# A change to a kernel

A Trainium2 kernel in raw Bass. Each change is traced through the code before it is run; then its result is given, and at the end why.

## The inputs

From the reference program:

~~~python
D_MODEL = 1024
BATCH = 1
SEQ = 256
DEPTH = 2
D_FF = 2816
GDN_HEADS = 8
GDN_DK = 128
GDN_DV = 128
CONV_K = 4
CHUNK = 64
MLA_HEADS = 8
Q_LORA = 384
KV_LORA = 256
QK_NOPE = 128
QK_ROPE = 64
V_HEAD = 128
ROPE_THETA = 10000.0
Q_BLOCK = 128
EPS = 1e-6
N_MOD = 9
GDN_QK = GDN_HEADS * GDN_DK
GDN_V = GDN_HEADS * GDN_DV
GDN_CONV_C = 2 * GDN_QK + GDN_V
MLA_QK = QK_NOPE + QK_ROPE
IN_SIZES = (GDN_CONV_C, GDN_V, GDN_HEADS, GDN_HEADS, Q_LORA, KV_LORA, QK_ROPE, D_MODEL, D_MODEL)
N_IN = GDN_CONV_C + GDN_V + 2 * GDN_HEADS + Q_LORA + KV_LORA + QK_ROPE + 2 * D_MODEL
GRID_W = 64
CTX_LEN = 256
N_MIXERS = 3
SSD_D_INNER = 2 * D_MODEL
SSD_HEAD_DIM = 64
SSD_N_HEADS = SSD_D_INNER // SSD_HEAD_DIM
SSD_N_GROUPS = 4
SSD_D_STATE = 128
SSD_CONV_W = 5
SSD_CHUNK = 128
SSD_GN = SSD_N_GROUPS * SSD_D_STATE
SSD_CONV_DIM = SSD_D_INNER + 2 * SSD_GN
SSD_IN_DIM = SSD_D_INNER + SSD_CONV_DIM + 2 * SSD_N_HEADS
POOL_WINDOWS = (2, 4, 8, 16)
POOL_GROUPS = 4
HY_ORDER = 2
def setup_inputs(seed=0):
    out = dict(first_inputs(seed))
    for name, value in second_inputs(seed + 1).items():
        if name != "x":
            out[name + "_2"] = value
    return out
def setup_inputs(seed=0):
    import zlib
    import numpy as np
    out = dict(_drawn_inputs(seed))
    spreads = {}
    factors = {'ada_b': 2.724,
     'mla_q_lat_gain': 8.0,
     'mla_kv_lat_gain': 4.514,
     'mla_q_norm': 8.0,
     'mla_k_norm': 8.0,
     'ctx_2': 3.927,
     'c_ctx_2': 3.368,
     'ssd_conv_b_2': 8.0,
     'ssd_d_2': 6.351,
     'ssd_norm_g_2': 13.66,
     'pool_b_2': 33.154,
     'pool_scale_2': 7.406}
    for name, (base, spread) in spreads.items():
        noise = np.random.default_rng([zlib.crc32(name.encode()), seed]).standard_normal(out[name].shape)
        drawn = base * np.exp(spread * noise) if base else spread * noise
        out[name] = __import__('jax').numpy.asarray(drawn.astype(out[name].dtype))
    for name, factor in factors.items():
        out[name] = (out[name] * factor).astype(out[name].dtype)
    return out
~~~

## The kernel

This version passes the check below. Parts that the changes do not touch are left out, as marked.

~~~python
import math
from contextlib import ExitStack
import numpy as np
import concourse.bass as bass
from concourse import mybir
from concourse.alu_op_type import AluOpType as ALU
ACT = mybir.ActivationFunctionType
F32, F32R, I32 = mybir.dt.float32, mybir.dt.float32r, mybir.dt.int32
AX = mybir.AxisListType
P = 128
T = 256
D = 1024
KD = D // P
FT = 2816 // P
EPS = 1e-6
N_MOD = 9
DEPTH = 2
UNIT = 8
SLOTS = 8
AHEAD = 4
# ... lines 21 to 24 left out
HEADS = 8
GROUP = 4
LEVELS = 5
HALF = P // 2
# ... lines 29 to 32 left out
SH = 32
ROWS = 2 * SH
N_X, N_BC = 16, 4
SW_RING = 6
Z_BANKS = (4, 7)
TINY = 1.0e-30
Q_TILES, K_TILES = 8, 8
LAT_Q, LAT_KV = 3, 2
ROPE = 64
# ... lines 42 to 73 left out
def constants():
# ... lines 75 to 81 left out
    row, col = i[:, None] % HALF, np.arange(HALF)[None, :]
# ... lines 83 to 103 left out
    for b in range(2):
        half = (i // ROPE == b).astype(np.float32)
# ... lines 106 to 115 left out
        rows, cols = box(T // GRID_W, w), box(GRID_W, w)
# ... lines 117 to 119 left out
def tiles(w):
    k, m = w.shape
    return w.reshape(k // P, P, m // P, P).transpose(0, 2, 1, 3)
def by_tile(w):
    return tiles(w).transpose(1, 2, 0, 3)
# ... lines 125 to 134 left out
    for at, v in parts:
        c[at : at + v.shape[0], 0] = v
    return c
def first_mix_units(w_in, q_up, kv_up, branch_a, branch_b, w_out):
    at = np.cumsum([0, 3072, 1024, 8, 8, 384, 256, 64, 1024, 1024])
# ... lines 140 to 152 left out
    out.append(by_row(kv[:, :, P:].reshape(256, -1)))
    gate_b, branch_a, branch_b = by_tile(gate_b), by_tile(branch_a), by_tile(branch_b)
    kinds = dict(a=branch_a, b=branch_b, g=gate_b)
    gates = np.stack([kinds[kind][m] for kind, m in GATE_UNITS])
    out += [by_tile(gate_a), gates, by_tile(w_out)]
    return out
GATE_UNITS = [("g", 0), ("g", 1)]
for _m in range(KD):
    GATE_UNITS += [("a", _m), ("b", _m)] + ([("g", _m + 2)] if _m + 2 < KD else [])
def ssd_in_units(w_in, context):
    xbc = w_in[:, 2048:5120][:, : (20 if context else 24) * P]
    dt = np.concatenate([w_in[:, 5120:5184], np.zeros((D, P - 64), np.float32)], 1)
# ... lines 165 to 172 stand in the diff
def ada_tiles(w):
    return w.T.reshape(-1, P, D)
class Stage:
    def __init__(self, kind, block, layer, n=0, on_ctx=False, n_conv=0, vec=0, n_vec=3, ada0=0, ada_n=0,
                 gate_add=0.0, gate_scale=None, what=None, ada_units=ADA_UNITS, late_gate=False):
# ... lines 178 to 196 left out
        at, n = PAR2[name]
        return p.par2[:, self.layer, at : at + n]
    def at(self, name):
        return self.base.get(name, 0)
# ... lines 201 to 205 left out
def signals(st):
# ... lines 207 to 231 left out
    if kind == "attn":
        n = dict(head_rinv=8, head_normed=8, masked=8, scored=8, weighed=8, weights_out=8, weights_turned=8, ob_out=8,
                 mixed=8, max_ready=8, exped=8, den_ready=8, gate_act=KD)
    if kind == "gates":
        n = dict(gate_act=KD, y_step=16, o_split=2, o_rounded=2, y_split=3, y_rounded=3, y_ready=8, x_ready=8)
    if kind == "ssd_in":
        k = st.n_conv
        n = dict(sturned=10 if st.on_ctx else 8, sturn_out=10 if st.on_ctx else 8, cols_done=1, cols_ready=1)
        n |= dict(xw_ready=16, state_sum=8, state_out=8) if st.on_ctx else dict(tables_rounded=1, cb_done=4, cb_out=4)
        n |= dict(proj_out=k + 1, conv_step=3 * k, conv_done=k, act_done=k, conv_pad=4,
                 gate_fn=5 if st.on_ctx else 6, dt_step=6 if st.on_ctx else 7, dt_ready=1 if st.on_ctx else 2)
    if kind == "mix":
# ... lines 244 to 250 stand in the diff
    if kind == "final":
        n = dict(sq_ready=SQ_STEPS if st.gathered else KD - 1, last_sq=1, sum_done=1, norm_step=1, root_ready=1, rinv_ready=1, y_normed=8)
    if st.ada_n:
        n |= dict(ada_summed=st.ada_n)
        if kind != "head":
            n |= dict(c_row_full=16, c_row_ready=1)
    if st.late_gate:
        n |= dict(mod_prep=2)
    return n
def plan_of(stages):
    base, unit, tile = {}, 0, 0
    for st in stages:
        st.base = dict(base)
        st.unit0 = unit
# ... lines 265 to 269 left out
class Program:
    def __init__(self, nc, ctx, stages, dram):
        self.nc, self.stages, self.dram = nc, stages, dram
# ... lines 273 to 301 left out
        self.mod_g = sb("mod_g", [P, 3, KD])
        self.row_parts = self.over("row_parts", 0, [P, T], F32R)
        self.cos = sb("cos", [P, T])
        self.sin = sb("sin", [P, T])
        self.neg_r = self.over("neg_r", 0, [P, 2, P], F32R)
        self.rows = sb("rows", [P, T])
        self.rows2 = self.rinv
        self.soft = sb("soft", [P, T])
# ... lines 310 to 343 left out
        self.rinv16 = self.soft
# ... lines 345 to 361 left out
        self.sz_sums = self.tmp[:, 4:8]
        self.sz_part = self.sin[:]
        self.sw = self.over("sw", 65536, [P, SW_RING, 3 * P])
        self.gy_hi = self.over("gy_hi", 16384, [P, 16, T], F32R)
# ... lines 366 to 371 stand in the diff
        self.p_hi = self.over("p_hi", 32768, [P, KD, T], F32R)
        self.p_lo = self.over("p_lo", 40960, [P, KD, T], F32R)
        self.head_row = self.over("head_row", 8192, [P, D])
        self.positions = self.tmp[:, 4].bitcast(I32)
# ... lines 376 to 383 left out
        self.psum = ctx.enter_context(nc.psum_tensor("psum", [P, 8, 512], F32))
        self.sem = {}
# ... lines 386 to 399 left out
    def c(self, name):
        at, n = CONST[name]
        return self.const[:, at : at + n]
    def pick(self, name, t):
        at = CONST[name][0]
        return self.const[:, at + 15 - t : at + 31 - t]
    def sxbc(self, t):
        return self.xl[:, t] if t < 16 else self.bc[:, t - 16]
# ... lines 408 to 425 left out
def split_hi(p, act, s, g=0):
    if isinstance(g, int):
        s, g = s + 8 * g, 0
        if s >= p.n_units:
            return
    slot, turn = s % SLOTS, s // SLOTS
    act.wait_ge(p.sem[f"raw_full_{slot}"], g * 16 + (turn + 1) * 16)
    p.nc.scalar.activation(
        p.w_hi[:, slot].rearrange("p k m -> p (k m)"), p.raw[:, slot], ACT.Copy
    ).then_inc(p.sem["hi_ready"], 1)
def split_lo(p, dve, s, g=0):
    if isinstance(g, int):
        s, g = s + 8 * g, 0
        if s >= p.n_units:
            return
    slot = s % SLOTS
    dve.wait_ge(p.sem["hi_ready"], g * 8 + (s + 1))
    p.nc.vector.tensor_tensor(
        p.w_lo[:, slot].rearrange("p k m -> p (k m)"), p.raw[:, slot],
        p.w_hi[:, slot].rearrange("p k m -> p (k m)").bitcast(F32), ALU.subtract,
    ).then_inc(p.sem["lo_ready"], 1)
def load_units(p, sp, late):
    w = p.dram["stream"]
    def load(g, c):
        if not isinstance(g, int) or g > 0:
            sp.wait_ge(p.sem["unit_done"], g * SLOTS + (c - SLOTS + 1))
        sp.dma_start(p.raw[:, c], w[g * SLOTS + c]).then_inc(p.sem[f"raw_full_{c}"], 16)
# ... lines 453 to 464 left out
def three_pass(p, out, slot, k, hi, lo, start, stop, skip=False):
    mm = p.nc.tensor.matmul
    mm(out, p.w_hi[:, slot, k], hi, start=start, stop=False, skip_group_check=skip)
    mm(out, p.w_lo[:, slot, k], hi, start=False, stop=False, skip_group_check=skip)
    return mm(out, p.w_hi[:, slot, k], lo, start=False, stop=stop, skip_group_check=skip)
def first_pair(p, pe, st, outs):
    a, u0, mm = st.at, st.unit0, p.nc.tensor.matmul
    one_bank = len(outs) == 1
    halves = [outs[0][:, 0:T], outs[0][:, T : 2 * T]] if one_bank else outs
    for b, out in enumerate(halves):
        pe.wait_ge(p.sem["lo_ready"], u0 + b + 1)
# ... lines 476 to 482 left out
    for b, out in enumerate(halves):
# ... lines 484 to 488 left out
        ins.then_inc(p.sem["unit_done"], 1)
# ... lines 490 to 527 left out
def prep_vector(p, dve, st):
# ... lines 529 to 540 left out
    if st.n_vec == 3:
        v.tensor_scalar(p.mod_g[:, n], mod[:, 2], st.gate_add, st.gate_scale[n], ALU.add, ALU.mult).then_inc(
            p.sem["mod_prep"], 1)
    dve.wait_ge(p.sem["mod_prep"], prep + st.n_vec)
def late_gate(p, dve, st):
    v, n, done = p.nc.vector, st.n, st.at("mod_prep")
    at = (3 * n + 2) * KD
# ... lines 548 to 551 left out
    dve.wait_ge(p.sem["mod_prep"], done + 1)
    v.tensor_scalar(p.mod_g[:, n], p.mod[:, 3 * n + 2], st.gate_add, st.gate_scale[n], ALU.add, ALU.mult).then_inc(
        p.sem["mod_prep"], 1)
    dve.wait_ge(p.sem["mod_prep"], done + 2)
def norm_gpsimd(p, pool, st):
    a, x, mult = st.at, st.x(p), ALU.mult
# ... lines 558 to 564 left out
    for m in range(KD - 1):
        if a("x_ready"):
            pool.wait_ge(p.sem["x_ready"], a("x_ready") - KD + m + 1)
# ... lines 568 to 574 left out
def last_square(p, dve, st):
# ... lines 576 to 582 left out
    if a("x_ready"):
        dve.wait_ge(p.sem["x_ready"], a("x_ready"))
    p.nc.vector.tensor_tensor(p.tmp[:, m], x[:, m], x[:, m], ALU.mult).then_inc(p.sem["last_sq"], 1)
def norm_tensor(p, pe, st):
    a, mm, ones = st.at, p.nc.tensor.matmul, p.c("ones")[:, 0:1]
# ... lines 588 to 602 left out
        ins = mm(p.psum[:, 3, c * P : c * P + P], p.root[:, c : c + 1].to_broadcast([P, P]), p.c("ident"),
                 start=True, stop=True)
    ins.then_inc(p.sem["rinv_ready"], 1)
def root_scalar(p, act, st):
    p.nc.scalar.activation(p.table[:], p.c("eps"), ACT.Sqrt)
    act.wait_ge(p.sem["sum_done"], st.at("sum_done") + 1)
    p.nc.scalar.activation(p.mean[:], p.psum[:, 2, 0:2], ACT.Sqrt, bias=p.c("eps"), scale=1.0 / D).then_inc(
        p.sem["root_ready"], 1)
def root_vector(p, dve, st):
    dve.wait_ge(p.sem["root_ready"], st.at("root_ready") + 1)
    p.nc.vector.reciprocal(p.root[:], p.mean[:]).then_inc(p.sem["norm_step"], 1)
# ... lines 614 to 659 left out
def ffn_tensor(p, pe, st):
    a, u0 = st.at, st.unit0
    def up(g, c):
        for b in range(2):
# ... lines 664 to 666 left out
            pe.wait_ge(p.sem["lo_ready"], g * 8 + (s + 1))
# ... lines 668 to 670 left out
            ins.then_inc(p.sem["unit_done"], 1)
# ... lines 672 to 679 left out
    for m in range(KD):
        if m >= 4:
            pe.wait_ge(p.sem["x_ready"], a("x_ready") + m - 3)
        for k in range(FT):
            unit, chunk = divmod(m * FT + k, UNIT)
            s = u0 + 2 * FT + unit
            if chunk == 0:
                pe.wait_ge(p.sem["lo_ready"], s + 1)
# ... lines 688 to 691 left out
            if chunk == UNIT - 1:
                ins.then_inc(p.sem["unit_done"], 1)
def ffn_scalar(p, act, st):
    a, u0, nc = st.at, st.unit0, p.nc
# ... lines 696 to 701 left out
    for t in range(FT):
# ... lines 703 to 705 left out
        act.wait_ge(p.sem["unit_done"], u0 + 2 * t + 2)
# ... lines 707 to 717 left out
def ffn_vector(p, dve, st):
    a, u0, nc, x = st.at, st.unit0, p.nc, st.x(p)
# ... lines 720 to 724 left out
    for t in range(FT):
# ... lines 726 to 728 left out
        dve.wait_ge(p.sem["unit_done"], u0 + 2 * t + 2)
# ... lines 730 to 744 left out
    for j in range(FT):
# ... lines 746 to 748 left out
        for m, end in enumerate(ends):
            if j == min(end + 1, FT - 1):
# ... lines 751 to 753 left out
                dve.wait_ge(p.sem["unit_done"], u0 + 2 * FT + end + 1)
                nc.vector.scalar_tensor_tensor(
                    x[:, m], p.psum[:, 4 + m % 4, 0:T], p.mod_g[:, st.n, m : m + 1], x[:, m], ALU.mult, ALU.add
                ).then_inc(p.sem["x_ready"], 1)
# ... lines 758 to 760 left out
def project_tensor(p, pe, st):
    a, u0, nc = st.at, st.unit0, p.nc
    def one(g, c):
        if not isinstance(g, int) or 8 * g + c >= 4:
            pe.wait_ge(p.sem["proj_out"], g * 8 + (a("proj_out") + c - 3))
        pe.wait_ge(p.sem["lo_ready"], g * 8 + (u0 + c + 1))
# ... lines 767 to 769 left out
        ins.then_inc(p.sem["unit_done"], 1)
# ... lines 771 to 778 left out
                ins = nc.tensor.matmul(p.psum[0:16, 7, 0:T], p.pick("row", h), p.inv[:, h], start=h == 0, stop=h == 15)
# ... lines 780 to 797 left out
def gate_cols(p, pe, st):
    a, mm, ident = st.at, p.nc.tensor.matmul, p.c("ident")
    rows = p.rows[0 : 32 + HEADS]
# ... lines 801 to 807 left out
def length_row(p, pe, st, t):
# ... lines 809 to 812 left out
    p.nc.tensor.matmul(
        p.psum[:, LENGTH_BANKS[t % 3], 0:T], p.pick_r[:, t : t + 1].to_broadcast([P, P]), p.len_parts[:],
        start=True, stop=True).then_inc(p.sem["len_row"], 1)
def project_scalar(p, act, st):
    a, u0, nc = st.at, st.unit0, p.nc
# ... lines 818 to 824 left out
    def head(g, c):
        if c > 1 or not isinstance(g, int) or g:
            split_hi(p, act, u0 + AHEAD + c, g)
        act.wait_ge(p.sem["unit_done"], g * 8 + (u0 + c + 1))
# ... lines 829 to 833 left out
        nc.scalar.activation(p.conv_in[:, c % 4, 3 : 3 + T], raw, ACT.Copy).then_inc(
# ... lines 835 to 851 left out
            nc.scalar.activation(p.rinv[0:16], p.rinv[0:16], ACT.Sqrt).then_inc(p.sem["o_root"], 1)
            act.wait_ge(p.sem["o_root"], a("o_root") + 1)
            nc.scalar.activation(p.len_parts[0:16], p.rinv[0:16], ACT.Copy).then_inc(p.sem["o_root"], 1)
# ... lines 855 to 859 left out
        act.wait_ge(p.sem["unit_done"], u0 + t + 1)
        out, func = (p.lat[:, (t - 25) % 7], ACT.Copy) if t < 31 else (p.z[:, t - 31], ACT.Silu)
        nc.scalar.activation(out, p.psum[:, PROJ_BANKS[t % 4], 0:T], func).then_inc(p.sem["proj_out"], 1)
def gate_scalar(p, act, st):
    f, a = p.nc.scalar.activation, st.at
    ba, dt_bias = p.lat[:, 6], st.par(p, "dt_bias")[32 : 32 + HEADS]
    soft, fn = p.soft[32 : 32 + HEADS], a("gate_fn")
# ... lines 867 to 871 left out
    f(soft, soft, ACT.Exp, scale=-1.0).then_inc(p.sem["gate_fn"], 1)
    act.wait_ge(p.sem["gate_fn"], fn + 4)
    f(soft, soft, ACT.Ln, bias=1.0).then_inc(p.sem["gate_fn"], 1)
# ... lines 875 to 881 left out
        pool.wait_ge(p.sem["unit_done"], st.unit0)
# ... lines 883 to 885 left out
        pool.wait_ge(p.sem["unit_done"], st.unit0 + 1)
# ... lines 887 to 889 left out
    a, u0, nc = st.at, st.unit0, p.nc
# ... lines 891 to 918 left out
            dve.wait_ge(p.sem["o_root"], a("o_root") + 2)
# ... lines 920 to 931 left out
            dve.wait_ge(p.sem["len_row"], a("len_row") + h + 1)
# ... lines 933 to 967 left out
        i, bank = h % GROUP, ROW_BANKS[h // GROUP][h % GROUP]
# ... lines 969 to 1009 left out
        at = lambda name, per: a(name) + gq * per
# ... lines 1011 to 1058 left out
    v, rows = p.nc.vector, p.rinv[0:16]
# ... lines 1060 to 1065 left out
    dve.wait_ge(p.sem["len_row"], gdn.at("len_row") + h + 1)
# ... lines 1067 to 1070 left out
    a, v, rows = st.at, p.nc.vector, p.var[0:16]
# ... lines 1072 to 1075 left out
def lat_split(p, dve, st, first, last):
    a, v, gain, b = st.at, p.nc.vector, st.par(p, "lat_gain"), first // LAT_Q
# ... lines 1078 to 1179 left out
def row_tiles(p, pe, gdn, gq):
    for i in range(GROUP):
        h = gq * GROUP + i
        for b in range(2):
            pick = p.pick_r[:, 32 - 32 * b + h : 33 - 32 * b + h].to_broadcast([P, P])
# ... lines 1185 to 1187 left out
def gdn_tensor(p, pe, st):
    a, nc, mm = st.at, p.nc, p.nc.tensor.matmul
    ident = p.c("ident")
# ... lines 1191 to 1209 left out
        at = lambda name, per: a(name) + gq * per
# ... lines 1211 to 1299 left out
        ins = mm(p.psum[0:16, 0, 0:T], p.pick("row", t // LAT_Q), p.lat_sq[:, t], start=t == 0, stop=t == LAT_Q + LAT_KV - 1)
# ... lines 1301 to 1311 left out
        ins = p.nc.tensor.matmul(p.psum[0:16, 5, 0:T], p.pick("row", h), p.o_square(h), start=h == 0, stop=h == HEADS - 1)
# ... lines 1313 to 1315 left out
        pe.wait_ge(p.sem["o_root"], gdn.at("o_root") + 1)
# ... lines 1317 to 1320 left out
    ).then_inc(p.sem["len_row"], 1)
# ... lines 1322 to 1359 left out
    a, u0, nc, mm = st.at, st.unit0, p.nc, p.nc.tensor.matmul
# ... lines 1361 to 1386 left out
    rows = p.psum[0:16, 6, 0:T]
    for u in range(6):
        pe.wait_ge(p.sem["lo_ready"], u0 + u + 1)
        for b in range(2):
            ins = tile(2 * u + b, LAT_Q, u * UNIT + 4 * b, 0)
        ins.then_inc(p.sem["unit_done"], 1)
# ... lines 1393 to 1401 left out
        pe.wait_ge(p.sem["lo_ready"], u0 + 6 + u + 1)
        for b in range(4):
            ins = tile(12 + 4 * u + b, LAT_KV, (6 + u) * UNIT + 2 * b, LAT_Q)
        ins.then_inc(p.sem["unit_done"], 1)
# ... lines 1406 to 1415 left out
        pe.wait_ge(p.sem["lo_ready"], u0 + 8 + k + 1)
# ... lines 1417 to 1429 left out
        ins.then_inc(p.sem["unit_done"], 1)
# ... lines 1431 to 1437 left out
        ins = mm(p.psum[:, 6, T + 16 * c : T + 16 * c + 16], p.rinv16[0:16, c * P : c * P + P], p.c("ident")[0:16, 0:16],
                 start=True, stop=True)
    ins.then_inc(p.sem["cols_done"], 1)
def up_scalar(p, act, st):
    a, u0, nc, f = st.at, st.unit0, p.nc, p.nc.scalar.activation
# ... lines 1443 to 1448 left out
                f(p.rinv[0:16], p.rinv[0:16], ACT.Sqrt).then_inc(p.sem["o_root"], 1)
# ... lines 1450 to 1452 left out
        act.wait_ge(p.sem["unit_done"], u0 + (j // 2 if j < 12 else 6 + (j - 12) // 4) + 1)
# ... lines 1454 to 1456 left out
    act.wait_ge(p.sem["unit_done"], u0 + 10)
# ... lines 1458 to 1464 left out
    a, u0, nc, v = st.at, st.unit0, p.nc, p.nc.vector
# ... lines 1466 to 1501 left out
def gate_a(p, pe, attn, m):
    s = attn.unit0 + m
    pe.wait_ge(p.sem["lo_ready"], s + 1)
# ... lines 1505 to 1507 left out
        ins = three_pass(p, p.psum[:, GATE_A_BANKS[m], 0:T], s % SLOTS, k, p.h_hi[:, k], p.h_lo[:, k], k == 0, k == UNIT - 1)
    ins.then_inc(p.sem["unit_done"], 1)
def gate_a_scalar(p, act, attn, m):
    act.wait_ge(p.sem["unit_done"], attn.unit0 + m + 1)
    p.nc.scalar.activation(p.tmp[:, m], p.psum[:, GATE_A_BANKS[m], 0:T], ACT.Tanh, scale=0.5).then_inc(p.sem["gate_act"], 1)
def attn_tensor(p, pe, st):
    a, nc, mm = st.at, p.nc, p.nc.tensor.matmul
    q0, q1, both = slice(0, P), slice(P, T), slice(0, T)
    def length(h):
        mm(p.psum[:, 2 + h % 2, 0:T], p.c("ident")[0:16, HEADS + h : HEADS + h + 1].to_broadcast([16, P]),
           p.rinv16[0:16], start=True, stop=True).then_inc(p.sem["head_rinv"], 1)
# ... lines 1519 to 1545 left out
                ins = nc.tensor.transpose(p.psum[:, 6, part], p.sm[:, h % (ATTN_AHEAD + 1), part], p.c("ident"))
# ... lines 1547 to 1556 left out
def attn_vector(p, dve, st):
# ... lines 1558 to 1569 left out
    for i in range(HEADS + 1):
# ... lines 1571 to 1586 left out
        if i:
            h = i - 1
            dve.wait_ge(p.sem["exped"], a("exped") + h + 1)
            v.reciprocal(p.rden[:, h % 2], p.den[:, h % 2]).then_inc(p.sem["den_ready"], 1)
# ... lines 1591 to 1595 left out
def attn_scalar(p, act, st):
# ... lines 1597 to 1600 left out
    for i in range(HEADS + ATTN_AHEAD + 1):
# ... lines 1602 to 1612 left out
        if ATTN_AHEAD <= i < HEADS + ATTN_AHEAD:
# ... lines 1614 to 1617 left out
            f(p.pt[:, h % 2], p.psum[:, 6, 0 : 3 * P], ACT.Copy).then_inc(p.sem["weights_out"], 1)
        if i > ATTN_AHEAD:
            h = i - ATTN_AHEAD - 1
            act.wait_ge(p.sem["mixed"], a("mixed") + h + 1)
            f(p.qn[:, h], p.psum[:, 4, 0:T], ACT.Copy).then_inc(p.sem["ob_out"], 1)
LAST_GATE = GATE_UNITS.index(("g", KD - 1))
Y_PARTS = ((0, 4), (4, 7), (7, 8))
def gates_tensor(p, pe, st):
    a, u0 = st.at, st.unit0
    pe.wait_ge(p.sem["ob_out"], a("ob_out"))
    freed = []
    for n, (kind, m) in enumerate(GATE_UNITS):
# ... lines 1630 to 1633 left out
        pe.wait_ge(p.sem["lo_ready"], u0 + n + 1)
# ... lines 1635 to 1640 left out
        ins.then_inc(p.sem["unit_done"], 1)
    for m in range(KD):
        s = u0 + len(GATE_UNITS) + m
        pe.wait_ge(p.sem["lo_ready"], s + 1)
        if m >= 4:
            pe.wait_ge(p.sem["x_ready"], a("x_ready") + m - 3)
# ... lines 1647 to 1651 left out
        ins.then_inc(p.sem["unit_done"], 1)
def gates_scalar(p, act, st):
    a, u0, f = st.at, st.unit0, p.nc.scalar.activation
# ... lines 1655 to 1657 left out
    for b, src in enumerate((p.qkv[:, 0:HEADS], p.qn[:])):
        f(p.o_hi[:, 8 * b : 8 * b + 8], src, ACT.Copy).then_inc(p.sem["o_rounded"], 1)
    def round_y(n):
        first, last = Y_PARTS[n]
        act.wait_ge(p.sem["y_ready"], a("y_ready") + last)
        f(p.h_hi[:, first:last], p.y[:, first:last], ACT.Copy).then_inc(p.sem["y_rounded"], 1)
    for n, (kind, m) in enumerate(GATE_UNITS):
        split_hi(p, act, u0 + AHEAD + n)
        if kind == "g":
            act.wait_ge(p.sem["unit_done"], u0 + n + 1)
# ... lines 1668 to 1677 left out
def gates_vector(p, dve, st):
    a, u0, v, x = st.at, st.unit0, p.nc.vector, st.x(p)
# ... lines 1680 to 1683 left out
    def low_y(n):
        first, last = Y_PARTS[n]
# ... lines 1686 to 1689 left out
    for n, (kind, m) in enumerate(GATE_UNITS):
        split_lo(p, dve, u0 + AHEAD + n)
        if kind == "a":
            dve.wait_ge(p.sem["unit_done"], u0 + n + 1)
# ... lines 1694 to 1696 left out
        if kind == "b":
            dve.wait_ge(p.sem["unit_done"], u0 + n + 1)
# ... lines 1699 to 1709 left out
    for m in range(KD):
# ... lines 1711 to 1713 left out
        dve.wait_ge(p.sem["unit_done"], u0 + len(GATE_UNITS) + 1 + m)
        v.scalar_tensor_tensor(
            x[:, m], p.psum[:, 4 + m % 4, 0:T], p.mod_g[:, 1, m : m + 1], x[:, m], ALU.mult, ALU.add
        ).then_inc(p.sem["x_ready"], 1)
SSD_BANKS = (5, 4, 7, 6)
def turned_at(st, u):
    if st.on_ctx and u in (8, 9):
# ... lines 1721 to 1729 left out
def ssd_in_tensor(p, pe, st):
    a, u0, mm, ident, n_bc = st.at, st.unit0, p.nc.tensor.matmul, p.c("ident"), st.n_dt
    last = 7 + 2 * st.on_ctx
    def turn(j):
        s0, s1 = turned_pair(st, j)
        pe.wait_ge(p.sem["act_done"], a("act_done") + (s1 - N_X + 1 if s1 >= N_X else s1 + n_bc + 1))
# ... lines 1736 to 1768 left out
    for u in range(2, st.n_conv + 1):
        if u >= 4:
            pe.wait_ge(p.sem["proj_out"], a("proj_out") + u - 3)
        pe.wait_ge(p.sem["lo_ready"], u0 + u + 1)
# ... lines 1773 to 1775 left out
        ins.then_inc(p.sem["unit_done"], 1)
# ... lines 1777 to 1780 left out
        if not st.on_ctx and u in (17, 19, 21, 23):
            b_by_c((u - 17) // 2)
        if st.on_ctx and u in (16, 20):
# ... lines 1784 to 1796 left out
def ssd_in_scalar(p, act, st):
    a, u0, f, n_bc = st.at, st.unit0, p.nc.scalar.activation, st.n_dt
# ... lines 1799 to 1814 left out
    def b_by_c(g):
        act.wait_ge(p.sem["cb_done"], a("cb_done") + g + 1)
        f(p.cbt[:, g], p.psum[:, 2 + g % 2], ACT.Copy).then_inc(p.sem["cb_out"], 1)
    def state(g):
        for d in range(2):
            act.wait_ge(p.sem["state_sum"], a("state_sum") + 2 * g + d + 1)
            f(p.state[:, d, g * 512 : g * 512 + 512], p.psum[:, 2 + d], ACT.Copy).then_inc(p.sem["state_out"], 1)
    if not st.on_ctx:
        f(p.ident_r[:], p.c("ident"), ACT.Copy).then_inc(p.sem["tables_rounded"], 1)
    for u in range(st.n_conv + 1):
# ... lines 1825 to 1827 left out
        act.wait_ge(p.sem["unit_done"], u0 + u + 1)
        raw = p.psum[:, SSD_BANKS[u % 4], 0:T]
        if u == n_bc:
            f(p.rows[0:ROWS], raw[0:ROWS], ACT.Copy).then_inc(p.sem["proj_out"], 1)
        else:
# ... lines 1833 to 1836 left out
            f(raw_in[:, k % 4, 2 : 2 + T], raw, ACT.Copy).then_inc(p.sem["proj_out"], 1)
# ... lines 1838 to 1843 left out
        if not st.on_ctx and u == n_bc + 3:
            act.wait_ge(p.sem["dt_step"], a("dt_step") + 7)
            f(p.row_parts[0:ROWS], p.rows[0:ROWS], ACT.Copy).then_inc(p.sem["gate_fn"], 1)
        if not st.on_ctx and u in (18, 20, 22, 24):
# ... lines 1848 to 1876 left out
def ssd_in_gpsimd(p, pool, st):
    a, raw_in = st.at, p.sconv_of(st)
    pool.wait_ge(p.sem["unit_done"], st.unit0)
# ... lines 1880 to 1899 left out
    a, u0, v, n_bc = st.at, st.unit0, p.nc.vector, st.n_dt
# ... lines 1901 to 1932 left out
def step_rows(p, dve, st):
# ... lines 1934 to 1939 left out
    rows, dt, decay, e = p.rows[0:ROWS], p.soft[0:ROWS], p.rinv[0:ROWS], p.var
# ... lines 1941 to 1954 left out
    else:
# ... lines 1956 to 1958 left out
        v.tensor_tensor(p.soft[0:ROWS], p.sin[0:ROWS], rows, ALU.subtract).then_inc(p.sem["dt_ready"], 1)
def turn_tiles(p, pe, st, sources, sem_done, sem_out):
    a = st.at
    for i, (s0, s1) in enumerate(sources):
        if i >= 4:
            pe.wait_ge(p.sem[sem_out], a(sem_out) + i - 3)
        for n in range(4):
            src = (s0, s1)[n // 2][:, n % 2 * P : n % 2 * P + P]
            ins = p.nc.tensor.transpose(p.psum[:, i % 4, n * P : n * P + P], src, p.c("ident"))
# ... lines 1968 to 1972 left out
def z_unit(p, pe, st, t):
    u0 = st.unit0
    if t >= 2:
        pe.wait_ge(p.sem["sz_made"], st.at("sz_made") + t - 1)
    pe.wait_ge(p.sem["lo_ready"], u0 + t + 1)
    for k in range(UNIT):
# ... lines 1979 to 1984 stand in the diff
    pe.wait_ge(p.sem["dt_ready"], a("dt_ready"))
    pe.wait_ge(p.sem["cols_ready"], a("cols_ready"))
    pe.wait_ge(p.sem["cb_out"], a("cb_out"))
    pe.wait_ge(p.sem["tables_rounded"], a("tables_rounded") + 1)
    def row(i):
        h, d = item(i)
        r = d * SH + h
        if i >= 4:
            pe.wait_ge(p.sem["sx_exp"], a("sx_exp") + i - 3)
        mm(p.psum[:, (i + 2) % 4], p.pick_r[:, r : r + 1].to_broadcast([P, P]),
           p.row_parts[:].unsqueeze(1).broadcast_to([P, 2, T]), start=True, stop=False)
        mask = p.neg_r[:, d]
        mm(p.psum[:, (i + 2) % 4, T * (1 - d) : T * (1 - d) + T], p.ident_r[:],
           mask.unsqueeze(1).broadcast_to([P, 2, P]), start=False, stop=True).then_inc(p.sem["g_row"], 1)
    def products(q):
        h, d = item(2 * q)
        bank = 5 + q // 2 % 2
        if d == 0 and q >= 4:
            pe.wait_ge(p.sem["sy_out"], a("sy_out") + q // 2 - 1)
# ... lines 2004 to 2015 left out
        ins.then_inc(p.sem["sy_part"], 1)
    for q in range(SH + 2):
        if q < SH:
            row(2 * q)
# ... lines 2020 to 2025 stand in the diff
            products(q - 2)
def mix_scalar(p, act, st):
    a, u0, f = st.at, st.unit0, p.nc.scalar.activation
    def tanh(t):
        act.wait_ge(p.sem["unit_done"], u0 + t + 1)
        if t >= 3:
            act.wait_ge(p.sem["sz_gated"], a("sz_gated") + t - 2)
        f(p.z_gate[t % 3][:], p.psum[:, Z_BANKS[t % 2], 0:T], ACT.Tanh, scale=0.5).then_inc(p.sem["gate_act"], 1)
    act.wait_ge(p.sem["cols_ready"], a("cols_ready"))
    act.wait_ge(p.sem["dt_ready"], a("dt_ready"))
    f(p.neg_r[:], p.c("neg").rearrange("p (d n) -> p d n", d=3)[:, 0:3:2], ACT.Copy).then_inc(
# ... lines 2037 to 2039 left out
    for q in range(SH):
        if q % 2 == 0 and q >= 4:
            tanh(q // 2)
        for i in (2 * q, 2 * q + 1):
# ... lines 2044 to 2049 left out
                act.wait_ge(p.sem["sy_part"], a("sy_part") + (i - SW_RING) // 2 + 1)
            at = (P, 3 * P, 4 * P) if d == 0 else (0, P, 3 * P)
            for s in range(2):
                ins = f(p.sw[:, i % SW_RING, at[s] - at[0] : at[s + 1] - at[0]], p.psum[:, (i + 2) % 4, at[s] : at[s + 1]], ACT.Exp,
                        bias=p.scols[:, 0, s, d * SH + h : d * SH + h + 1])
# ... lines 2055 to 2060 stand in the diff
        g, n = t // 4, t % 4
        pool.wait_ge(p.sem["sz_gated"], a("sz_gated") + t + 1)
        if n == 0:
            tt(p.sz_sums[:, g], p.sxbc(t), p.sxbc(t), ALU.mult).then_inc(p.sem["sz_sq"], 1)
            return
        if t > 1:
            pool.wait_ge(p.sem["sz_added"], a("sz_added") + 3 * g + n - 1)
        tt(p.sz_part, p.sxbc(t), p.sxbc(t), ALU.mult).then_inc(p.sem["sz_sq"], 1)
        pool.wait_ge(p.sem["sz_sq"], a("sz_sq") + t + 1)
        tt(p.sz_sums[:, g], p.sz_sums[:, g], p.sz_part, ALU.add).then_inc(p.sem["sz_added"], 1)
    for q in range(SH):
        for i in (2 * q, 2 * q + 1):
# ... lines 2073 to 2075 left out
            tt(p.c_exp[:, i % 4], p.sxbc(N_X + N_BC + i // 16), p.g_exp[:, i % 4], ALU.mult).then_inc(p.sem["c_dec"], 1)
# ... lines 2077 to 2080 left out
def mix_vector(p, dve, st):
    a, u0, v = st.at, st.unit0, p.nc.vector
    dve.wait_ge(p.sem["cb_out"], a("cb_out"))
    def gate(t):
        z = p.z_gate[t % 3][:]
        dve.wait_ge(p.sem["gate_act"], a("gate_act") + t + 1)
        v.scalar_tensor_tensor(z, z, 1.0, p.psum[:, Z_BANKS[t % 2], 0:T], ALU.add, ALU.mult).then_inc(p.sem["sz_made"], 1)
    def out(j):
# ... lines 2089 to 2091 left out
        ).then_inc(p.sem["sy_out"], 1)
        dve.wait_ge(p.sem["sy_out"], a("sy_out") + j + 1)
        dve.wait_ge(p.sem["sz_made"], a("sz_made") + j + 1)
        v.tensor_tensor(p.sxbc(j), p.sxbc(j), p.z_gate[j % 3][:], ALU.mult).then_inc(p.sem["sz_gated"], 1)
    gate(0)
    gate(1)
    for q in range(SH):
        for i in (2 * q, 2 * q + 1):
            h, d = item(i)
            dve.wait_ge(p.sem["sx_exp"], a("sx_exp") + i + 1)
            part = p.sw[:, i % SW_RING]
            v.tensor_tensor(part, part, p.cbt[:, h // 8, P * d : P * d + 3 * P], ALU.mult).then_inc(p.sem["sw_ready"], 1)
        if q % 2:
            split_lo(p, dve, u0 + AHEAD + q // 2)
# ... lines 2106 to 2177 stand in the diff
    def turn(i):
        pe.wait_ge(p.sem["h_ready"], a("h_ready") - KD + (2 * i + 2 if i < 3 else KD))
        for n in range(4):
            src = p.h_f32[:, 2 * i + n // 2, n % 2 * P : n % 2 * P + P]
            ins = p.nc.tensor.transpose(p.psum[:, i, n * P : n * P + P], src, p.c("ident"))
        ins.then_inc(p.sem["sturned"], 1)
    def pooled(g):
        pe.wait_ge(p.sem["sturn_out"], a("sturn_out") + g + 1)
        for t in (2 * g, 2 * g + 1):
            if t >= 4:
                pe.wait_ge(p.sem["mix_split"], a("mix_split") + t - 3)
# ... lines 2189 to 2192 left out
    def mixed(g):
        s = u0 + g // 2
        pe.wait_ge(p.sem["mix_split"], a("mix_split") + 2 * g + 2)
        if g % 2 == 0:
            pe.wait_ge(p.sem["lo_ready"], s + 1)
        if g == 1:
            pe.wait_ge(p.sem["sturn_out"], a("sturn_out") + 4)
        for b in range(2):
            t = 2 * g + b
            if t >= 4:
                pe.wait_ge(p.sem["x_ready"], a("x_ready") + t - 3)
# ... lines 2204 to 2206 left out
            if t % 4 == 3:
                ins.then_inc(p.sem["unit_done"], 1)
# ... lines 2209 to 2223 left out
def pool_scalar(p, act, st):
# ... lines 2225 to 2234 left out
    def high(g):
        for t in (2 * g, 2 * g + 1):
            act.wait_ge(p.sem["pooled"], a("pooled") + t + 1)
            f(p.p_hi[:, t], p.psum[:, 4 + t % 4, 0:T], ACT.Copy).then_inc(p.sem["mix_rounded"], 1)
# ... lines 2239 to 2253 left out
def pool_vector(p, dve, st):
    a, u0, v, x = st.at, st.unit0, p.nc.vector, st.x(p)
    bias = st.par(p, "pool_b")
    def low(g):
        for t in (2 * g, 2 * g + 1):
            dve.wait_ge(p.sem["mix_rounded"], a("mix_rounded") + t + 1)
            v.tensor_tensor(p.p_lo[:, t], p.psum[:, 4 + t % 4, 0:T], p.p_hi[:, t].bitcast(F32), ALU.subtract).then_inc(
                p.sem["mix_split"], 1)
    def out(g):
        for t in (2 * g, 2 * g + 1):
            if t % 4 == 3:
                dve.wait_ge(p.sem["unit_done"], u0 + t // 4 + 1)
# ... lines 2266 to 2271 left out
            v.tensor_tensor(x[:, t], x[:, t], p.sz[:, t % 2], ALU.add).then_inc(p.sem["x_ready"], 1)
    v.tensor_tensor(p.mod_g[:, 1], p.mod_g[:, 1], st.par(p, "pool_scale"), ALU.mult).then_inc(p.sem["pool_factor"], 1)
# ... lines 2274 to 2292 left out
def fetch_scalar(p, act, st):
    if st.at("x_ready"):
        act.wait_ge(p.sem["x_ready"], st.at("x_ready"))
# ... lines 2296 to 2299 left out
STAGES = {
    "tensor": dict(norm=norm_tensor, ffn=ffn_tensor, project=project_tensor, gdn=gdn_tensor,
                   up=up_tensor, attn=attn_tensor, gates=gates_tensor, ssd_in=ssd_in_tensor,
                   mix=mix_tensor, ssd_out=ssd_out_tensor, pool=pool_tensor, final=norm_tensor),
# ... lines 2304 to 2306 left out
    "vector": dict(norm=norm_vector, ffn=ffn_vector, project=project_vector, gdn=gdn_vector,
                   up=up_vector, attn=attn_vector, gates=gates_vector, ssd_in=ssd_in_vector,
                   mix=mix_vector, ssd_out=ssd_out_vector, pool=pool_vector, final=final_vector),
# ... lines 2310 to 2314 left out
def plan():
    stages = []
# ... lines 2317 to 2319 left out
    def branch(n, vec, tiles, which, n_vec=3, fetch=None, **more):
# ... lines 2321 to 2356 left out
    for at, st in enumerate(stages):
# ... lines 2358 to 2360 left out
        if st.kind in ("ffn", "gates", "ssd_out", "pool"):
            st.norm = next(nxt for nxt in stages[at + 1 :] if nxt.kind != "prep")
            st.norm.gathered = True
        if st.kind == "gdn":
            stages[at - 1].gdn = stages[at + 1].gdn = st
        if st.kind == "up":
            st.attn = stages[at + 1]
        if st.kind == "ssd_in":
            st.n_dt = N_BC if st.on_ctx else 2 * N_BC
            if st.on_ctx:
                st.next_norm = stages[at + 2]
# ... lines 2372 to 2377 stand in the diff
        p = Program(nc, ctx, stages, dram)
        loads = [(p.par1[:], dram["par1"]), (p.x[:], dram["x"])]
        late = [(p.const[:, N_FIRST:], dram["const"][:, N_FIRST:]), (p.par2[:], dram["par2"])]
        n_loads = p.n_loads = 16 * len(loads)
        block = ctx.enter_context(nc.Block())
        first = next(st for st in stages if st.kind == "norm")
        def walk(eng, which):
            for st in stages:
# ... lines 2386 to 2423 left out
def gather_inputs(i):
# ... lines 2425 to 2434 left out
    w_in = g("ssd_w_in")[0]
# ... lines 2436 to 2458 left out
    return dict(stream=stream, ada=ada, par1=par1, par2=par2, c=c, x=tokens(f("x")[0]), ctx=tokens(g("ctx")[0]), means=window_means(), const=constants(),
                positions=np.broadcast_to(f("positions").astype(np.int32), (P, T)))
# ... lines 2461 to 2474 left out
~~~

## The check

Each version is built for the chip and then run in the instruction-level simulator with its race detector on. The run must end, and the outputs must be finite and agree with the reference within bounds. A version can fail by a data race, a semaphore race, a deadlock, NaN or inf, wrong values, a read of memory that it has not written, or a refusal by the build. The simulator fills memory that was never written with NaN and refuses most reads of bytes that still belong to an earlier tile. The race detector takes semaphore waits and drains, with what follows from them, as order. Queue order serves between TensorE's matmuls and transposes, except in the row-tile case below; on another engine it does not order a compute instruction's write after an earlier compute instruction's read, whatever the distance. It also counts as data races, when nothing orders them, two engines on one PSUM bank and 32-partition quadrant, reads included; two matmuls from different row tiles of one tiling mode into one bank and quadrant; and two Pool instructions in which different Q7 cores both read or both write the same 16 partitions, the cores being counted from each operand's start partition. A wait on an engine's compute instruction covers its earlier compute instructions. Most reads of SBUF or PSUM bytes last written under another tensor's name are refused, padding included.

## Change 1, to the kernel above

~~~diff
--- before.py
+++ after.py
@@ -165,8 +165,8 @@
     xs, bc = xbc[:, : N_X * P], xbc[:, N_X * P :]
     return [by_tile(np.concatenate([bc, dt, xs], 1))]
 def ssd_out_units(w_in, w_out):
-    out = tiles(w_out).transpose(1, 0, 2, 3).reshape(KD * 2, UNIT, P, P).transpose(0, 2, 1, 3)
-    return [by_tile(w_in[:, :2048]), out]
+    out = tiles(w_out).reshape(4, 4, 4, 2, P, P).transpose(0, 2, 3, 1, 4, 5).reshape(KD * 2, UNIT, P, P)
+    return [by_tile(w_in[:, :2048]), out.transpose(0, 2, 1, 3)]
 def pool_units(w):
     w = w.reshape(4, 2, P, 2, P).transpose(0, 3, 1, 2, 4)
     return [w.reshape(2, UNIT, P, P).transpose(0, 2, 1, 3)]
@@ -244,7 +244,7 @@
         n = dict(tables_rounded=1, g_row=64, sx_exp=64, g_exp=64,
                  c_dec=64, sw_ready=64, sy_part=32, sy_out=16, gate_act=16, sz_made=16, sz_gated=16, sz_sq=16, sz_added=12)
     if kind == "ssd_out":
-        n = dict(sz_summed=1, sz_var=2, o_root=1, len_row=4, gy_scaled=16, mix_rounded=16, mix_split=16, x_ready=8)
+        n = dict(sz_summed=3, sz_var=4, o_root=2, len_row=4, gy_scaled=16, mix_rounded=16, mix_split=16, x_ready=8)
     if kind == "pool":
         n = dict(sturned=4, sturn_out=4, pooled=8, mix_rounded=8, mix_split=8, pool_out=6,
                  pool_factor=1, pool_step=8, x_ready=8)
@@ -366,6 +366,7 @@
         self.gy_lo = self.over("gy_lo", 32768, [P, 16, T], F32R)
         self.sz = self.over("sz", 65536, [P, 2, T])
         self.z_gate = (self.var, self.rinv, self.soft)
+        self.rinv_first, self.rinv_last = self.cos, self.soft
         self.means = self.over("means", 49152, [P, 2, 4, T])
         self.h_f32 = self.over("h_f32", 8192, [P, KD, T])
         self.h_tok = self.over("h_tok", 0, [P, 2, D])
@@ -1979,6 +1980,12 @@
         ins = three_pass(p, p.psum[:, Z_BANKS[t % 2], 0:T], (u0 + t) % SLOTS, k, p.h_hi[:, k], p.h_lo[:, k],
                          k == 0, k == UNIT - 1)
     ins.then_inc(p.sem["unit_done"], 1)
+def first_sums(p, pe, added, made):
+    pe.wait_ge(p.sem["sz_added"], added + 9)
+    pe.wait_ge(p.sem["sz_made"], made + N_X - 1)
+    for g in range(3):
+        ins = p.nc.tensor.matmul(p.psum[0:16, Z_BANKS[0], 0:T], p.pick("row", g), p.sz_sums[:, g], start=g == 0, stop=g == 2)
+    ins.then_inc(p.sem["sz_summed"], 1)
 def mix_tensor(p, pe, st):
     a, mm = st.at, p.nc.tensor.matmul
     pe.wait_ge(p.sem["proj_out"], a("proj_out"))
@@ -2020,6 +2027,8 @@
             row(2 * q + 1)
             if q == 0:
                 pe.wait_ge(p.sem["sturn_out"], a("sturn_out"))
+            if q == SH - 2:
+                first_sums(p, pe, a("sz_added"), a("sz_made"))
             if q % 2 and q >= 3 and q // 2 + 1 < N_X:
                 z_unit(p, pe, st, q // 2 + 1)
         if q >= 2:
@@ -2055,6 +2064,11 @@
             ins.then_inc(p.sem["sx_exp"], 1)
         if q % 2:
             split_hi(p, act, u0 + AHEAD + q // 2)
+    root_of(p, act, st.out, 0)
+def root_of(p, act, out, last):
+    rows = (p.rinv_first, p.rinv_last)[last][0:16]
+    act.wait_ge(p.sem["sz_var"], out.at("sz_var") + 2 * last + 2)
+    p.nc.scalar.activation(rows, rows, ACT.Sqrt).then_inc(p.sem["o_root"], 1)
 def mix_gpsimd(p, pool, st):
     a, tt = st.at, p.nc.gpsimd.tensor_tensor
     def square(t):
@@ -2106,72 +2120,98 @@
         elif q >= 4:
             out(q // 2 - 2)
             gate(q // 2)
+    inverse_of(p, dve, st.out, 0)
     out(N_X - 2)
     out(N_X - 1)
+def inverse_of(p, dve, out, last):
+    v, rows, done = p.nc.vector, (p.rinv_first, p.rinv_last)[last][0:16], out.at("sz_var") + 2 * last
+    dve.wait_ge(p.sem["sz_summed"], out.at("sz_summed") + last + 1)
+    v.tensor_scalar(rows, p.psum[0:16, (Z_BANKS[0], 3)[last], 0:T], 1.0 / 512, 4 * EPS, ALU.mult, ALU.add).then_inc(
+        p.sem["sz_var"], 1)
+    dve.wait_ge(p.sem["sz_var"], done + 1)
+    v.reciprocal(rows, rows).then_inc(p.sem["sz_var"], 1)
 def ssd_out_tensor(p, pe, st):
     a, u0, mm = st.at, st.unit0, p.nc.tensor.matmul
-    pe.wait_ge(p.sem["sy_out"], a("sy_out"))
-    for g in range(4):
-        pe.wait_ge(p.sem["sz_added"], a("sz_added") - 9 + 3 * g)
-        ins = mm(p.psum[0:16, 6, 0:T], p.pick("row", g), p.sz_sums[:, g], start=g == 0, stop=g == 3)
-    ins.then_inc(p.sem["sz_summed"], 1)
-    pe.wait_ge(p.sem["o_root"], a("o_root") + 1)
-    for g in range(4):
-        mm(p.psum[:, g, 0:T], p.c("ident")[0:16, g : g + 1].to_broadcast([16, P]), p.rinv16[0:16],
+    def row(g):
+        if g != 1 and g != 2:
+            pe.wait_ge(p.sem["o_root"], a("o_root") + (1 if g == 0 else 2))
+        rows = p.rinv_last if g == 3 else p.rinv_first
+        mm(p.psum[:, g, 0:T], p.c("ident")[0:16, g : g + 1].to_broadcast([16, P]), rows[0:16],
            start=True, stop=True).then_inc(p.sem["len_row"], 1)
-    for m in range(KD):
-        if m >= 2:
-            pe.wait_ge(p.sem["x_ready"], a("x_ready") + m - 1)
+    def unit(u):
+        g, half = divmod(u, 4)
+        s = u0 + u
+        if g == 0 and 1 <= half <= 2:
+            pe.wait_ge(p.sem["sy_out"], a("sy_out") - 2 + half)
+        pe.wait_ge(p.sem["lo_ready"], s + 1)
         for b in range(2):
-            s = u0 + 2 * m + b
-            pe.wait_ge(p.sem["lo_ready"], s + 1)
-            for k in range(UNIT):
-                if m == 0:
-                    pe.wait_ge(p.sem["mix_split"], a("mix_split") + 8 * b + k + 1)
-                ins = three_pass(p, p.psum[:, 4 + m % 2, 0:T], s % SLOTS, k, p.gy_hi[:, 8 * b + k], p.gy_lo[:, 8 * b + k],
-                                 k == 0 and b == 0, k == UNIT - 1 and b == 1)
-            ins.then_inc(p.sem["unit_done"], 1)
+            for k in range(4):
+                if half == 0 and b == 0:
+                    pe.wait_ge(p.sem["mix_split"], a("mix_split") + 4 * g + k + 1)
+                ins = three_pass(p, p.psum[:, 4 + half, b * T : b * T + T], s % SLOTS, 4 * b + k,
+                                 p.gy_hi[:, 4 * g + k], p.gy_lo[:, 4 * g + k],
+                                 g == 0 and b == 0 and k == 0, g == 3 and k == 3, skip=True)
+            if u == N_X - 1 and b == 0:
+                ins.then_inc(p.sem["sz_summed"], 1)
+        ins.then_inc(p.sem["unit_done"], 1)
+    for g in range(3):
+        row(g)
+    for u in range(N_X):
+        unit(u)
+        if u == 0:
+            pe.wait_ge(p.sem["sz_added"], a("sz_added"))
+            mm(p.psum[0:16, 3, 0:T], p.pick("row", 3), p.sz_sums[:, 3], start=True, stop=True).then_inc(
+                p.sem["sz_summed"], 1)
+        if u == 5:
+            row(3)
 def ssd_out_scalar(p, act, st):
     a, u0, f = st.at, st.unit0, p.nc.scalar.activation
-    act.wait_ge(p.sem["sz_var"], a("sz_var") + 2)
-    f(p.rinv16[0:16], p.rinv16[0:16], ACT.Sqrt).then_inc(p.sem["o_root"], 1)
-    for t in range(N_X):
-        act.wait_ge(p.sem["gy_scaled"], a("gy_scaled") + t + 1)
-        f(p.gy_hi[:, t], p.sxbc(t), ACT.Copy).then_inc(p.sem["mix_rounded"], 1)
-        if t < 2:
-            split_hi(p, act, u0 + AHEAD + t)
-    for t in range(2, N_X):
+    for g in range(4):
+        for t in range(4 * g, 4 * g + 4):
+            act.wait_ge(p.sem["gy_scaled"], a("gy_scaled") + t + 1)
+            f(p.gy_hi[:, t], p.sxbc(t), ACT.Copy).then_inc(p.sem["mix_rounded"], 1)
+        if g == 0:
+            root_of(p, act, st, 1)
+        else:
+            split_hi(p, act, u0 + AHEAD + 2 * g - 2)
+            split_hi(p, act, u0 + AHEAD + 2 * g - 1)
+    for t in range(6, N_X):
         split_hi(p, act, u0 + AHEAD + t)
 def ssd_out_vector(p, dve, st):
     a, u0, v, x = st.at, st.unit0, p.nc.vector, st.x(p)
-    dve.wait_ge(p.sem["sz_summed"], a("sz_summed") + 1)
-    v.tensor_scalar(p.rinv16[0:16], p.psum[0:16, 6, 0:T], 1.0 / 512, 4 * EPS, ALU.mult, ALU.add).then_inc(p.sem["sz_var"], 1)
-    dve.wait_ge(p.sem["sz_var"], a("sz_var") + 1)
-    v.reciprocal(p.rinv16[0:16], p.rinv16[0:16]).then_inc(p.sem["sz_var"], 1)
     gain = st.par(p, "norm_g")
     def low(t):
         dve.wait_ge(p.sem["mix_rounded"], a("mix_rounded") + t + 1)
         v.tensor_tensor(p.gy_lo[:, t], p.sxbc(t), p.gy_hi[:, t].bitcast(F32), ALU.subtract).then_inc(p.sem["mix_split"], 1)
-    for t in range(N_X):
-        dve.wait_ge(p.sem["len_row"], a("len_row") + t // 4 + 1)
-        v.scalar_tensor_tensor(
-            p.sxbc(t), p.sxbc(t), gain[:, t : t + 1], p.psum[:, t // 4, 0:T], ALU.mult, ALU.mult
-        ).then_inc(p.sem["gy_scaled"], 1)
-        if t:
-            low(t - 1)
-        if t % 8 == 7:
-            split_lo(p, dve, u0 + AHEAD + t // 8)
-    low(N_X - 1)
-    for t in range(2, N_X):
+    for g in range(4):
+        dve.wait_ge(p.sem["len_row"], a("len_row") + g + 1)
+        for t in range(4 * g, 4 * g + 4):
+            v.scalar_tensor_tensor(
+                p.sxbc(t), p.sxbc(t), gain[:, t : t + 1], p.psum[:, g, 0:T], ALU.mult, ALU.mult
+            ).then_inc(p.sem["gy_scaled"], 1)
+            if t % 4:
+                low(t - 1)
+        low(4 * g + 3)
+        if g == 0:
+            inverse_of(p, dve, st, 1)
+        else:
+            split_lo(p, dve, u0 + AHEAD + 2 * g - 2)
+            split_lo(p, dve, u0 + AHEAD + 2 * g - 1)
+    for t in range(6, N_X):
         split_lo(p, dve, u0 + AHEAD + t)
-        if t % 2:
-            out_x(p, dve, st, x, t // 2 - 1)
+        if t >= 13:
+            out_x(p, dve, st, x, 2 * (t - 13))
+            out_x(p, dve, st, x, 2 * (t - 13) + 1)
     lead(p, dve, st)
+    out_x(p, dve, st, x, KD - 2)
     out_x(p, dve, st, x, KD - 1)
 def out_x(p, dve, st, x, m):
-    dve.wait_ge(p.sem["unit_done"], st.unit0 + 2 * m + 2)
+    if m == KD - 2:
+        dve.wait_ge(p.sem["sz_summed"], st.at("sz_summed") + 3)
+    else:
+        dve.wait_ge(p.sem["unit_done"], st.unit0 + 13 + m // 2)
     p.nc.vector.scalar_tensor_tensor(
-        x[:, m], p.psum[:, 4 + m % 2, 0:T], p.mod_g[:, 1, m : m + 1], x[:, m], ALU.mult, ALU.add
+        x[:, m], p.psum[:, 4 + m // 2, m % 2 * T : m % 2 * T + T], p.mod_g[:, 1, m : m + 1], x[:, m], ALU.mult, ALU.add
     ).then_inc(p.sem["x_ready"], 1)
 def pool_tensor(p, pe, st):
     a, u0, mm = st.at, st.unit0, p.nc.tensor.matmul
@@ -2372,6 +2412,7 @@
                 st.next_norm.gathered = st.next_norm.squared = True
             else:
                 st.mix = stages[at + 1]
+                st.mix.out = stages[at + 2]
     return stages
 def build(nc, dram, out, stages):
     with ExitStack() as ctx:
~~~

### Trace

1. Hunks in order.
- `ssd_out_units`: permutes the `w_out` tiles within the stream.
- `signals`: `ssd_out` counts become sz_summed=3, sz_var=4, o_root=2.
- `Program`: `rinv_first` is `cos`, `rinv_last` is `soft`.
- `first_sums`: bank 4 rows 0:16, sz_summed; called from `mix_tensor` at q=30.
- `root_of` and `inverse_of`: called at the end of `mix_scalar` and `mix_vector` (last=0) and from `ssd_out` (last=1); sz_var, o_root.
- `ssd_out_tensor`: rows in banks 0-3, a fourth sum in bank 3, sixteen units accumulating in banks 4-7, two output tiles per bank.
- `ssd_out_scalar`, `ssd_out_vector`: work by groups of four; splits regrouped.
- `out_x`: new bank, columns and waits.
- `plan`: `st.mix.out`.

2. Weights. `tiles(w_out)` is (16 k, 8 m, P, P). The reshape reads (g, kk, half, b) with k=4g+kk and m=2·half+b; the transpose gives (g, half, b, kk). Unit 4g+half therefore holds b·4+kk, which is what `s % SLOTS, 4 * b + k` with `gy_hi[:, 4 * g + k]` uses. Output m sits in bank 4+m//2, columns (m%2)·T, as `out_x` reads. Consistent.

3. Counts. sz_summed: first_sums 1, bank 3 sum 1, u=15 b=0 1; total 3. sz_var: two per `inverse_of`, total 4. o_root: 2. len_row 4. x_ready 8: m 0..5 at t=13,14,15, then 6 and 7. All match.

4. Does `first_sums` stall PE for ever at q=30? It needs sz_added 9 (squares 0..11) and sz_made 15 (gate(14)). Vector runs out(11) at q=26 and gate(14) at q=28, needing `sx_exp` up to 58; rows 60 and 61 are already issued. tanh(14) runs at scalar q=28 and waits for z_unit(14), issued at q=27. out(12), ahead of gate(14), needs products(25), already issued. The Pool lines that call `square` are left out, so their exact q is not seen; the printed waits form no cycle.

5. Bank 4 at `first_sums`: its last z tile is t=14 (t=15 uses bank 7). `made + N_X - 1` = 15 covers gate(14), and gate(14) waited on tanh(14). Later, unit(0) writes bank 4 after PE's o_root wait, which follows sz_var and thus the vector read. Ordered.

6. Is `soft` safe for `inverse_of(1)`? out(14) reads `z_gate[2]`, which is `soft`, and DVE queue order alone would not order the later write. But sz_summed+2 follows sz_added 12, whose last square waited sz_gated 16, so the read has completed. `cos` rows 0:16 are overwritten in mix; the passing code already overwrites `sin` through `sz_part`, so the pair cannot be relied on after mix there. The lines that fill `cos` are left out, and no verdict rests on them.

7. Banks 0-3 in `ssd_out`. row(0..2) follow o_root+1, issued on ACT after every Exp of mix, so the earlier reads are covered. The bank 3 sum comes after the same wait. row(3) waits o_root+2, after vector has read bank 3. Row 3 of `rinv_last` comes from `pick("row", 3)`; the other rows hold a finite root of 1/(4·EPS).

8. Liveness in `ssd_out`. unit(0) needs mix_split 4, and vector group 0 supplies it from len_row 1. The bank 3 sum after unit(0) releases `inverse_of(1)`, then `root_of(1)` on ACT after group 0. Units 4 and 5 need splits t=0,1, placed in group 1. row(3) after unit(5) gives len_row 4 for group 3, whose splits t=4,5 refill the slots of units 0 and 1, already done. No cycle.

9. Scaling early: sxbc tiles 0..3 are rewritten while Pool may still square 12..15, which are different tiles; tiles 4..11 come after `inverse_of(1)`, hence after sz_added 12. Tiles 12..15 need len_row 4, hence sz_added 12. `gy_hi` writes follow vector's out(15), which follows the last products. Closed.

10. Accumulation. Each bank gets start once, at g=0, b=0, k=0. By the Trainium skill's PSUM page that clears the written bits of the whole bank, so the first b=1 matmul overwrites columns T:2T, and later groups add. No second start occurs. For the first use of banks 5 and 6, sy_out 15 and 16 cover out(14) and out(15); bank 7 is covered by the same vector progress after gate(15).

11. Output reads. For m=0 and 1, unit_done u0+13 is unit 12, the last writer of bank 4; u0+14 finishes bank 5 and u0+15 bank 6. Those reads start with PE in a different bank. For m=6 the wait is `sz_summed + 3`, incremented by `if u == N_X - 1 and b == 0:`, that is, on the last matmul of columns 0:T of bank 7. PE then continues unit(15) with b=1: four k values of three matmuls, twelve in all, into `p.psum[:, 4 + half, T : 2T]`, also bank 7, on all 128 partitions. Meanwhile `out_x(KD - 2)` reads `p.psum[:, 7, 0:T]` on VectorE.

12. Could anything else delay that read until unit(15) ends? The preceding `split_lo` for t=15 is unit u0+19; its raw slot refill needs unit_done only through u0+12. out_x(5) needs unit 14. `lead`, whose body is left out, stood before the last `out_x` in the old code too, ahead of the wait for the final unit; no printed line makes it wait for the final unit_done. PE's b=1 matmuls contain no wait on x_ready. Nothing printed orders the m=6 read against the twelve writes. Disjoint columns do not help: the Trainium skill's PSUM page says that a TensorE write and a VectorE read in one bank and quadrant collide at any address. out_x(7) waits u0+16 and is sound.

13. Forecast. The weight order, counts, norms and liveness close. The early signal in the middle of unit 15 leaves a VectorE read of bank 7 unordered with TensorE writes to bank 7, in all four quadrants, on every schedule as far as semaphores go. The race detector should report it at the end of the first `ssd_out` stage as a PSUM bank conflict.

Verdict before the run: it fails with a data race (chance of passing: 5 in 100).

### Result

The version failed with a data race.

~~~text
PsumBankConflict: PSUM bank conflict (core 0): DVE READ(psum) and the earlier PE WRITE(psum) both use PSUM bank 7, partitions 0-31, and nothing orders them: the earlier instruction is PE instruction #17832 and engine DVE is only synchronized with PE instructions through #17820.
Prior Instruction I-29780 :  PE Matmult out=[dt.float32@psum_set+3840:[[4096, 128], [1, 256]]] in=[dt.float32r@gy_lo_set+3840:[[4096, 128], [1, 256]], dt.float32r@w_hi_set+3968:[[8192, 128], [1, 128]]] start_tensor_calc=False stop_tensor_calc=True tile_size=(128, 128) tile_position=(0, 0)  update:S[unit_done]++1
Current Instruction I-12005 : DVE TensorScalarPtr wait:S[sz_summed]>=3 out=[dt.float32@x_set+1536:[[2048, 128], [1, 256]]] in=[dt.float32@psum_set+3584:[[4096, 128], [1, 256]], dt.float32@mod_g_set+14:[[24, 128], [1, 1]], dt.float32@x_set+1536:[[2048, 128], [1, 256]]] op0=AluOpType.mult reverse0=False op1=AluOpType.add reverse1=False apply_transpose=False is_tensor_scalar_addr=False is_scalar_tensor_tensor=True is_tensor_tensor_scan=False negate_second_output=False  update:S[x_ready]++1
~~~

## Trying a fix

Step 11 found it: the DVE read waits `S[sz_summed]>=3`, covering PE through #17820; #17832, twelve matmuls later, ends unit 15's b=1 half in bank 7. The m=6 read needs unit 15's `unit_done`, and the early increment must leave the code and the count.

~~~diff
--- before.py
+++ after.py
@@ -245,5 +245,5 @@
                  c_dec=64, sw_ready=64, sy_part=32, sy_out=16, gate_act=16, sz_made=16, sz_gated=16, sz_sq=16, sz_added=12)
     if kind == "ssd_out":
-        n = dict(sz_summed=3, sz_var=4, o_root=2, len_row=4, gy_scaled=16, mix_rounded=16, mix_split=16, x_ready=8)
+        n = dict(sz_summed=2, sz_var=4, o_root=2, len_row=4, gy_scaled=16, mix_rounded=16, mix_split=16, x_ready=8)
     if kind == "pool":
         n = dict(sturned=4, sturn_out=4, pooled=8, mix_rounded=8, mix_split=8, pool_out=6,
@@ -2152,6 +2152,4 @@
                                  p.gy_hi[:, 4 * g + k], p.gy_lo[:, 4 * g + k],
                                  g == 0 and b == 0 and k == 0, g == 3 and k == 3, skip=True)
-            if u == N_X - 1 and b == 0:
-                ins.then_inc(p.sem["sz_summed"], 1)
         ins.then_inc(p.sem["unit_done"], 1)
     for g in range(3):
@@ -2207,8 +2205,5 @@
     out_x(p, dve, st, x, KD - 1)
 def out_x(p, dve, st, x, m):
-    if m == KD - 2:
-        dve.wait_ge(p.sem["sz_summed"], st.at("sz_summed") + 3)
-    else:
-        dve.wait_ge(p.sem["unit_done"], st.unit0 + 13 + m // 2)
+    dve.wait_ge(p.sem["unit_done"], st.unit0 + 13 + m // 2)
     p.nc.vector.scalar_tensor_tensor(
         x[:, m], p.psum[:, 4 + m // 2, m % 2 * T : m % 2 * T + T], p.mod_g[:, 1, m : m + 1], x[:, m], ALU.mult, ALU.add
~~~

For m=6 and m=7 `13 + m // 2` is 16, so both reads of bank 7 follow unit 15's last matmul; m=0 to 5 keep their waits. `sz_summed` now rises once in `first_sums` and once after unit 0, matching the count of 2. PE waits for neither output inside unit 15, so no cycle arises. The remaining risk is a second fault in later stages, chiefly an unprinted use of `cos` or of the reordered banks. Chance of passing: 88 in 100.

The patched version passed the check.

The run confirms that the later wait for m=6 and the count of 2 pass the check together; the patched version was not run on a chip. It cures the fault: the bank 7 reads now follow the last write there. It gives up the early `sz_summed` signal and with it the overlap of `out_x(KD - 2)` with the second half of unit 15. The printed lines show no other place with the same slip.

## Why change 1 failed

The rule is the check's, and the Trainium skill's PSUM page gives it too: a TensorE write and a VectorE read are kept apart by bank and quadrant, not by columns. Before the change, tiles 6 and 7 lay in banks 4 and 5, through `4 + m % 2`, and each read waited for its own tile's last unit.

A chip can be harmed: that page reports PSUM_COLLISION, with wrong read data, for such accesses when they overlap, disjoint columns included. Not run on a chip.

The trace in hindsight. Steps 11 and 12 decided it and hold: the signal came before the rest of unit 15, and no printed wait delayed the read past it. Step 4 left the position of `square` open, step 6 the filling of `cos`, and step 12 the body of `lead`. The failing run settles that `lead` adds no wait for the final unit, since VectorE had no later synchronization with TensorE. The patched version keeps the `first_sums`, `rinv_first` and `rinv_last` lines in use, which supports steps 4 to 7 in the simulator.

To carry over. When a semaphore is raised partway through a unit so that another engine may read one finished PSUM tile early, check every matmul issued after the signal: it must write a different bank or 32-partition quadrant, or be ordered after the read by a wait. Other columns of the same bank and quadrant are not enough.
